# A change to a kernel

A Trainium2 kernel in raw Bass. Each change is traced through the code before it is run; then its result is given, and at the end why.

## The inputs

From the reference program:

~~~python
D_MODEL = 1024
BATCH = 1
SEQ = 256
DEPTH = 2
N_MIXERS = 2
N_HGRN_LAYERS = (DEPTH + 1) // 2
N_DSA_LAYERS = DEPTH // 2
HGRN_EXPAND = 128
HGRN_HEADS = D_MODEL // HGRN_EXPAND
HGRN_DK = HGRN_EXPAND
HGRN_DV = D_MODEL // HGRN_HEADS
HGRN_CHUNK = 32
ATT_HEADS = 16
ATT_HEAD_DIM = D_MODEL // ATT_HEADS
ATT_KV_HEADS = 2
ATT_GROUP = ATT_HEADS // ATT_KV_HEADS
IDX_HEADS = 8
IDX_HEAD_DIM = 64
TOPK_MAX = 256
Q_BLOCK = 128
DSA_SPLITS = (ATT_HEADS * ATT_HEAD_DIM, ATT_KV_HEADS * ATT_HEAD_DIM, ATT_KV_HEADS * ATT_HEAD_DIM,
              IDX_HEADS * IDX_HEAD_DIM, IDX_HEAD_DIM, IDX_HEADS)
DSA_IN_WIDTH = sum(DSA_SPLITS)
REL_BUCKETS = 32
REL_MAX_DIST = 128
D_FF = 2816
CONV_WIDTH = 3
EPS = 1e-6
NEG_BIG = -1e30
TINY = 1e-30
N_A_LAYERS = DEPTH // 2
N_B_LAYERS = DEPTH - N_A_LAYERS
CHUNK = 128
GMLP_HALF = 2 * D_MODEL
GMLP_GROUPS = 16
GMLP_GROUP_DIM = GMLP_HALF // GMLP_GROUPS
N_HEADS = 8
QK_NOPE = 128
QK_ROPE = 64
V_DIM = 128
KV_RANK = 256
Q_RANK = 512
def setup_inputs(seed=0):
    out = dict(first_inputs(seed))
    for name, value in second_inputs(seed + 1).items():
        if name != "x":
            out[name + "_2"] = value
    return out
def setup_inputs(seed=0):
    import zlib
    import numpy as np
    out = dict(_drawn_inputs(seed))
    spreads = {}
    factors = {'ffn_conv_b': 2.789,
     'ffn_post_g_2': 3.678,
     'mix_pre_g_2': 2.957,
     'gmlp_ln_g_2': 6.76,
     'gmlp_ln_b_2': 6.932,
     'gmlp_b_s_2': 4.459,
     'kv_norm_g_2': 4.174,
     'kv_a_norm_g_2': 4.549,
     'mla_q_norm_g_2': 8.0}
    for name, (base, spread) in spreads.items():
        noise = np.random.default_rng([zlib.crc32(name.encode()), seed]).standard_normal(out[name].shape)
        drawn = base * np.exp(spread * noise) if base else spread * noise
        out[name] = __import__('jax').numpy.asarray(drawn.astype(out[name].dtype))
    for name, factor in factors.items():
        out[name] = (out[name] * factor).astype(out[name].dtype)
    return out
~~~

## The kernel

This version passes the check below. Parts that the changes do not touch are left out, as marked.

~~~python
from contextlib import ExitStack
import numpy as np
import concourse.bass as bass
from concourse import mybir
ALU = mybir.AluOpType
ACT = mybir.ActivationFunctionType
F32 = mybir.dt.float32
F32R = mybir.dt.float32r
I32 = mybir.dt.int32
AX_X = mybir.AxisListType.X
P = 128
L = 256
TB = L // P
D = 1024
KT = D // P
FF = 2816
NF = FF // P
RING = 6
HI_AHEAD = 4
AHEAD = 3
CHUNK = 1024
FFN_CHUNKS = 3 * NF
HG = 8
LEVELS = [0, 1, 2, 4, 8, 16, 32, 64, 128]
NH_A, NH_M = 16, 8
# ... lines 26 to 31 left out
ATT_W = P + L
# ... lines 33 to 35 left out
VROW = {}
# ... lines 37 to 42 left out
CC = {}
# ... lines 44 to 73 left out
    b = np.where(n < half, n, np.minimum(large, BUCKETS - 1))
    return [int(np.argmax(b == k)) for k in range(BUCKETS)] + [L]
# ... lines 76 to 88 stand in the diff
        v = lambda s, o: s.rearrange("p (k m) -> p k m", k=KT)[:, :, o:o + 64]
        return [(lambda s: v(s, 0), w[:, :, a:a + 64]), (lambda s: v(s, 64), w[:, :, a:a + 64])]
    def rows(w, r, a=0):
        return [(lambda s: s, w[r * P:(r + 1) * P, a:a + CHUNK])]
    chunks = []
    start = {}
    def phase(name, lst):
        start[name] = len(chunks)
        chunks.extend(lst)
    def ffn(name):
        start[name] = len(chunks)
# ... lines 100 to 110 stand in the diff
          + [rows(T["gmlp_w_in_2"][0], k, 2048 + hf * D) for hf in range(2) for k in range(8)]
          + [rows(T["gmlp_w_out_2"][0], k) for k in range(16)])
    ffn("ffn3")
# ... lines 114 to 120 stand in the diff
    for n in range(4):
        off = 0 if n < 2 else P
# ... lines 123 to 125 left out
    m0 = start["mla"] + 4
# ... lines 127 to 136 left out
    with ExitStack() as ctx:
# ... lines 138 to 144 left out
        x_hi = sb("x_hi", [P, KT, L], F32R)
        x_lo = sb("x_lo", [P, KT, L], F32R)
        h_hi = sb("h_hi", [P, 2, L], F32R)
        h_lo = sb("h_lo", [P, 2, L], F32R)
        H = sb("H", [P, KT, L])
        SQ = sb("SQ", [P, KT, L])
# ... lines 151 to 163 left out
        ones = sb("ones", [P, L])
        eps6 = sb("eps6", [P, 1])
# ... lines 166 to 171 left out
        ps = ctx.enter_context(nc.psum_tensor("ps", [P, 8, 512], F32))
        toe_dram = nc.dram_tensor("toe_dram", [NH_A, ATT_W], F32).ap()
        def cut(at, *shape):
            n = int(np.prod(shape))
            v = A[:, at:at + n]
            if len(shape) == 2:
                return v.rearrange("p (a b) -> p a b", a=shape[0])
            if len(shape) == 3:
                return v.rearrange("p (a b c) -> p a b c", a=shape[0], b=shape[1])
            return v
        K1 = 1024
        lf, kk, qq, bb = (cut(2 * n * K1, 8, L) for n in range(4))
        Vh, Gh, Z0 = cut(8 * K1, 2, D), cut(10 * K1, 8, L), cut(12 * K1, 8, L)
        Pd, P01 = cut(14 * K1, 2, 8, P), cut(16 * K1, 8, P)
        Z = [Z0, SQ[:, :, :]]
        toe = cut(0, NH_A, L)
        qA, kA, kI = cut(4 * K1, 8, L), cut(6 * K1, 2, L), cut(6 * K1 + 512, L)
        qI = cut(7 * K1, 4, L)
        vA = cut(8 * K1, 2, P)
        wI = cut(8 * K1 + 256, 2, 8)
        IS = cut(8 * K1 + 512, ATT_W)
        maskA = cut(9 * K1, ATT_W)
        m8 = cut(9 * K1 + 384, 2, 8)
        rl = cut(9 * K1 + 400, ATT_W)
# ... lines 196 to 204 stand in the diff
        bsB = cut(8 * K1, G2, P)
        lnsum, lnst = cut(16 * K1, 2, 4), cut(16 * K1 + 16, 2, 8)
        junk = SQ[:, :, :].rearrange("p a b -> p (a b)")
        kn, vm = cut(0, 8, L), cut(2 * K1, 2, D)
        kr = cut(4 * K1, L)
        cA = cut(4 * K1 + 256, 4, L)
        qn = cut(6 * K1, 8, L)
        qr = cut(8 * K1, 4, L)
        rtmp = cut(9 * K1, 3, L)
        c_ident = col(cst, CC["ident"], P)
        c_caus = col(cst, CC["causal"], ATT_W)
# ... lines 216 to 220 left out
        vcol = lambda name, j: vec[:, VROW[name] + j:VROW[name] + j + 1]
        acc = ps[:, 4:8, :].rearrange("p b (t l) -> p (b t) l", t=2)
        landed = [sem(f"landed{n}") for n in range(RING)]
        hi_done = sem("hi_done")
        lo_done = sem("lo_done")
        used = sem("used")
        chain = sem("chain")
# ... lines 228 to 230 left out
        def S(name):
            if name not in sems:
                sems[name] = sem(name)
            return sems[name]
        chain_n = [0]
        a_chain_n = [0]
        def linked(dve, ins):
            chain_n[0] += 1
            ins.then_inc(chain, 1)
            dve.wait_ge(chain, chain_n[0])
# ... lines 241 to 262 left out
        def load(sp, c, srcs, n=0, c0=None):
            c0 = c if c0 is None else c0
            s = c0 % RING
            if c0 >= RING:
                sp.wait_ge(lo_done, c - RING + 1)
# ... lines 268 to 271 left out
        def split_hi(act, c0, n=0):
            if c0 >= TOTAL:
                return
            s = c0 % RING
            act.wait_ge(landed[s], lands(c0) + 16 * n)
            if c0 >= RING:
                act.wait_ge(used, c0 - RING + 1 + RING * n)
            nc.scalar.activation(w_hi[:, s, :], raw[:, s, :], ACT.Copy).then_inc(hi_done, 1)
        def split_lo(dve, c0, n=0):
            if c0 >= TOTAL:
                return
            s = c0 % RING
            dve.wait_ge(hi_done, c0 + 1 + RING * n)
            nc.vector.tensor_tensor(w_lo[:, s, :], raw[:, s, :], w_hi[:, s, :].bitcast(F32), ALU.subtract)\
                .then_inc(lo_done, 1)
# ... lines 287 to 292 left out
        def feat_tile(pe, o, c0, m0=0, K=KT, n=0, x_wait=None, xk=0):
            s = c0 % RING
            whi, wlo = wv(s, K)
            for k in range(K):
                if x_wait is not None:
                    pe.wait_ge(*norm("x_lo_done", x_wait, k + 1))
                last = mm3(pe, o, whi[:, k, m0:m0 + P], wlo[:, k, m0:m0 + P], x_hi[:, xk + k, :], x_lo[:, xk + k, :],
                           k == 0, k == K - 1)
            return last
# ... lines 302 to 310 left out
        def down_rows(pe, c0, hi, lo, first, last):
            s = c0 % RING
            for j in range(KT):
                m = slice(j * P, j * P + P)
                mm = mm3(pe, acc[:, j, :], w_hi[:, s, m], w_lo[:, s, m], hi, lo, first and j % 2 == 0, last, group=False)
            return mm
# ... lines 317 to 337 left out
        def act_root(act, n, src, width, dst=None, eps=None):
            act.wait_ge(*norm("sum_done", n, 1))
            nc.scalar.activation((RT if dst is None else dst)[:, :], src, ACT.Sqrt, bias=(eps6 if eps is None else eps)[:, 0:1],
                                 scale=1.0 / width).then_inc(S("root_done"), 1)
# ... lines 342 to 376 left out
        FN = [f"ffn{f}" for f in range(6)]
# ... lines 378 to 439 left out
        def ffn_act(act, f):
# ... lines 441 to 446 left out
            def it(i, n, i0):
# ... lines 448 to 450 left out
                if conv:
# ... lines 452 to 454 left out
                    nc.scalar.activation(ga[:, :], gs[:, par, :], ACT.Identity, scale=conv_col(2, f, i),
                                         bias=conv_col("b", f, i)).then_inc(S("gate_tap"), 1)
# ... lines 457 to 462 left out
                if conv:
                    act.wait_ge(*tile("up_read", f, i + 1))
                    nc.scalar.activation(ua[:, :], us[:, :], ACT.Identity, scale=conv_col(2, f, NF + i),
                                         bias=conv_col("b", f, NF + i)).then_inc(S("up_tap"), 1)
# ... lines 467 to 563 left out
        def ffn_dve(dve, f):
            dve_recip(dve, FN[f], R)
            (conv_dve if f < 2 else plain_dve)(dve, f)
            dve.wait_ge(used, start[FN[f]] + 64)
# ... lines 568 to 591 left out
        def hgrn_pe(pe):
# ... lines 593 to 606 left out
            for t in range(16):
                pe.wait_ge(lo_done, c0 + t + 1)
                if t >= 4:
                    pe.wait_ge(S("hg_fq"), t - 3)
                feat_tile(pe, ps[:, t % 4, 0:L], c0 + t, x_wait="hg" if t == 0 else None).then_inc(used, 1)
                if t == 0:
                    pe.wait_ge(S("ones"), 1)
# ... lines 614 to 628 left out
            for l in range(1, 9):
                for c in (14 + 2 * l, 15 + 2 * l):
                    pe.wait_ge(lo_done, c0 + c + 1)
# ... lines 632 to 635 left out
                    else:
# ... lines 637 to 640 left out
                        feat_tile(pe, ps[:, t % 4, 0:L], c0 + c).then_inc(used, 1)
                if l == 5:
                    pe.wait_ge(S("hg_v"), 4)
                scores(l)
# ... lines 645 to 668 stand in the diff
            act.dma_start(pos_i[:, :], T["positions_2"].broadcast_to([P, L])).then_inc(S("in_pos"), 16)
            for c in range(HI_AHEAD):
                split_hi(act, c)
            act.wait_ge(S("vec_ps"), 1)
            a_linked(act, nc.scalar.activation(vec[:, :], ps[:, 0, :], ACT.Copy))
            for b in range(4):
                act.wait_ge(S("x_ps"), b + 1)
                nc.scalar.activation(H[:, 2 * b:2 * b + 2, :].rearrange("p a l -> p (a l)"), ps[:, 1 + b, :], ACT.Copy)\
# ... lines 677 to 681 left out
            nc.scalar.activation(lbt[:, 1, :], lbt[:, 0, :], ACT.Exp).then_inc(S("lb_e"), 1)
# ... lines 683 to 685 left out
            for t in range(16):
                split_hi(act, c0 + t + HI_AHEAD)
                if t == 8:
                    act.wait_ge(S("hg_fq"), 8)
                    flat = lambda v: v.rearrange("p a l -> p (a l)")
                    nc.scalar.activation(flat(bb), flat(lf), ACT.Sigmoid).then_inc(S("hg_sig"), 1)
                    nc.scalar.activation(flat(kk), flat(lf), ACT.Sigmoid, scale=-1.0).then_inc(S("hg_sig"), 1)
                if t == 10:
                    act.wait_ge(S("hg_fg"), 1)
                    nc.scalar.activation(flat(lf), flat(bb), ACT.Ln).then_inc(S("hg_ln"), 1)
                    nc.scalar.activation(flat(Z0), flat(Z0), ACT.Ln).then_inc(S("hg_ln"), 1)
            def exp(l):
                act.wait_ge(S("hg_sub"), l)
                nc.scalar.activation(flat(Z[l % 2]), flat(Z[l % 2]), ACT.Exp).then_inc(S("hg_exp"), 1)
            exp(1)
            for l in range(1, 9):
# ... lines 702 to 705 left out
                if l == 4:
                    act.wait_ge(used, c0 + 24)
                    act.wait_ge(S("hg_tok"), 1)
                    for b in range(4):
                        nc.scalar.activation(Vh[:, b // 2, (b % 2) * 512:(b % 2) * 512 + 512], ps[:, 4 + b, :], ACT.Copy,
                                             scale=r_tok[:, b // 2:b // 2 + 1]).then_inc(S("hg_v"), 1)
            for hg in range(2):
                act.wait_ge(S("hg_sc"), 33 + hg)
                nc.scalar.activation(P01[:, 4 * hg:4 * hg + 4, :].rearrange("p a l -> p (a l)"), ps[:, 4 + hg, :], ACT.Copy)\
# ... lines 715 to 733 stand in the diff
        TWO_PI_B = float(np.float32(2 * np.pi - 6.28125) // np.float32(2 ** -20) * 2 ** -20)
        TWO_PI_C = float(2 * np.pi - TWO_PI_A - TWO_PI_B)
        ROUND = 12582912.0
        def rope_angles(dve):
            dve.wait_ge(S("in_pos"), 16)
            linked(dve, nc.vector.tensor_copy(gs[:, 0, :], pos_i[:, :]))
            dve.wait_ge(S("in_cst"), 16)
            linked(dve, nc.vector.tensor_scalar(gs[:, 0, :], gs[:, 0, :], c_invf, None, ALU.mult))
# ... lines 742 to 751 left out
        def hgrn_dve(dve):
            flat = lambda v: v.rearrange("p a l -> p (a l)")
# ... lines 754 to 758 left out
            nc.vector.tensor_tensor(lbt[:, 0, :], vec[:, lb0:lb0 + KT], vec[:, lb0:lb0 + KT], ALU.subtract).then_inc(S("lb_z"), 1)
# ... lines 760 to 767 left out
            for t in range(16):
# ... lines 769 to 774 left out
                if t == 9:
                    dve.wait_ge(S("hg_sig"), 2)
                    base = chain_n[0]
                    for j in range(8):
                        nc.vector.tensor_scalar(bb[:, j, :], bb[:, j, :], lbt[:, 3, j:j + 1], lbt[:, 2, j:j + 1], ALU.mult, ALU.add)\
                            .then_inc(chain, 1)
                        nc.vector.tensor_scalar(kk[:, j, :], kk[:, j, :], lbt[:, 3, j:j + 1], None, ALU.mult).then_inc(chain, 1)
                    chain_n[0] += 16
                    dve.wait_ge(chain, base + 16)
                    linked(dve, nc.vector.tensor_scalar(flat(Z0), flat(bb), 1e-30, 2.0 ** 60, ALU.max, ALU.mult))
                    linked(dve, nc.vector.tensor_scalar(flat(Z0), flat(Z0), 1.0, None, ALU.min))
                    nc.vector.tensor_scalar(flat(bb), flat(bb), 2.0 ** -60, None, ALU.max).then_inc(S("hg_fg"), 1)
# ... lines 787 to 793 left out
            def sub(l):
# ... lines 795 to 800 left out
                nc.vector.tensor_tensor(zz[:, :, 1, :], b[:, :, 1, :], ref, ALU.subtract).then_inc(chain, 1)
                nc.vector.tensor_tensor(zz[:, :, 0, :], ref, b[:, :, 0, :], ALU.subtract).then_inc(S("hg_sub"), 1)
                chain_n[0] += 1
                dve.wait_ge(chain, chain_n[0])
            def mult(l):
# ... lines 806 to 809 left out
                nc.vector.tensor_tensor(zz[:, :, 1, :], zz[:, :, 1, :], v(qq)[:, :, 1, :], ALU.mult).then_inc(chain, 1)
                chain_n[0] += 1
                dve.wait_ge(chain, chain_n[0])
# ... lines 813 to 821 left out
            for l in range(1, 9):
# ... lines 823 to 829 left out
                split_lo(dve, cb + AHEAD)
                if l >= 5:
                    for c in (ca, cb):
# ... lines 833 to 942 stand in the diff
            c0 = start["dsa"]
            for t in range(7):
                pe.wait_ge(lo_done, c0 + t + 1)
                if t >= 4:
                    pe.wait_ge(S("ds_f"), t - 3)
                feat_tile(pe, ps[:, t % 4, 0:L], c0 + t, x_wait="ds" if t == 0 else None).then_inc(used, 1)
# ... lines 949 to 952 left out
            for c, n, bank in ((7, P, 4), (8, IDX_H, 5)):
                pe.wait_ge(lo_done, c0 + c + 1)
# ... lines 955 to 969 left out
            for j in range(8):
                pe.wait_ge(lo_done, c0 + 10 + j)
                pe.wait_ge(S("ds_vw") if j < 4 else S("ds_q"), 2 if j < 4 else j - 3)
                feat_tile(pe, ps[:, 4 + j % 4, 0:L], c0 + 9 + j).then_inc(used, 1)
            pe.wait_ge(S("ds_q"), 8)
            pe.wait_ge(S("ds_rl"), 8)
            def logits(h, o):
                q = slice(64 * (h % 2), 64 * (h % 2) + 64)
# ... lines 978 to 990 stand in the diff
            act_root(act, "ds", ps[:, 7, 0:L], D)
            for t in range(9):
                split_hi(act, c0 + t + HI_AHEAD)
            for h in range(IDX_H):
                act.wait_ge(S("ds_dot"), h + 1)
                if h >= 2:
                    act.wait_ge(S("ds_is"), h - 1)
# ... lines 998 to 1006 stand in the diff
            dve_recip(dve, "ds", R)
            dst = [kA[:, 0, :], kA[:, 1, :], kI] + [qI[:, j, :] for j in range(4)]
            for t in range(7):
                split_lo(dve, c0 + t + AHEAD)
# ... lines 1011 to 1026 left out
            for h in range(IDX_H):
                dve.wait_ge(S("ds_rl"), h + 1)
                r = (rl, rl2)[h % 2]
                for tb, w in ((0, slice(0, P)), (1, slice(P, ATT_W))):
                    x = nc.vector.scalar_tensor_tensor(IS[:, w], r[:, w], wI[:, tb, h:h + 1], (IS if h else c_caus)[:, w],
                                                       ALU.mult, ALU.add)
                    x.then_inc(S("ds_is") if tb else chain, 1)
                chain_n[0] += 1
                dve.wait_ge(chain, chain_n[0])
                dve.wait_ge(S("ds_is"), h + 1)
            for j in range(8):
                split_lo(dve, c0 + 9 + j + AHEAD)
                for tb, w in ((0, slice(0, P)), (1, slice(P, ATT_W))):
                    linked(dve, nc.vector.max(m8[:, tb, :], IS[:, w]))
                    linked(dve, nc.vector.match_replace(IS[:, w], m8[:, tb, :], IS[:, w], TAKEN))
                dve.wait_ge(used, c0 + 10 + j)
                nc.vector.tensor_tensor(qA[:, j, :], ps[:, 4 + j % 4, 0:L], R[:, :], ALU.mult).then_inc(S("ds_q"), 1)
            linked(dve, nc.vector.tensor_scalar(maskA, IS, TAKEN / 2, NEG, ALU.is_gt, ALU.mult))
            nc.vector.tensor_tensor(maskA, maskA, c_caus, ALU.add).then_inc(S("ds_mask"), 1)
# ... lines 1046 to 1057 stand in the diff
            for h in range(NH_A):
                if h >= 2:
                    pool.wait_ge(S("da_lsb"), h - 1)
                nc.gpsimd.tensor_tensor(comb[:, h % 2, 0:P], toe[:, h, P - 1::-1], maskA[:, 0:P], ALU.add)
                nc.gpsimd.tensor_tensor(comb[:, h % 2, P:ATT_W], toe[:, h, ::-1], maskA[:, P:ATT_W], ALU.add)\
# ... lines 1063 to 1073 left out
        def gmlp_pe(pe):
            c0 = start["gmlp"]
            for t in range(16):
                pe.wait_ge(lo_done, c0 + t + 1)
                if t >= 4:
                    pe.wait_ge(S("gm_us"), t - 3)
                feat_tile(pe, ps[:, t % 4, 0:L], c0 + t, x_wait="gm" if t == 0 else None).then_inc(used, 1)
# ... lines 1081 to 1092 left out
            for hf in range(2):
                if hf:
                    pe.wait_ge(S("gm_us"), 16)
                for k in range(KT):
                    c = c0 + 16 + 8 * hf + k
                    pe.wait_ge(lo_done, c + 1)
                    tok_rows(pe, 4 - 4 * hf, c, k, KT).then_inc(used, 1)
            pe.wait_ge(S("gm_v"), 8)
            for g in range(G2 + 1):
# ... lines 1102 to 1110 left out
                if g > 0:
                    k = g - 1
                    pe.wait_ge(lo_done, c0 + 33 + k)
                    pe.wait_ge(S("gm_glo"), k + 1)
                    down_rows(pe, c0 + 32 + k, x_hi[:, k % KT, :], x_lo[:, k % KT, :], k == 0, k == G2 - 1).then_inc(used, 1)
            pe_sum(pe, "gp", ps[:, 0, 0:L])
        def gmlp_act(act):
# ... lines 1118 to 1130 left out
            for hf in range(2):
# ... lines 1132 to 1134 left out
                for tb in range(TB):
                    for q in range(2):
                        nc.scalar.activation(V2[:, tb, hf * D + q * 512:hf * D + q * 512 + 512], ps[:, 4 - 4 * hf + 2 * tb + q, :],
                                             ACT.Gelu_apprx_tanh, scale=r_tok[:, tb:tb + 1],
                                             accum_out=lnsum[:, tb, 2 * hf + q:2 * hf + q + 1]).then_inc(S("gm_v"), 1)
# ... lines 1140 to 1228 left out
        def kv_pe(pe):
# ... lines 1230 to 1238 left out
            for h in range(NH_M):
                c = c0 + 3 + h // 4
                if h % 4 == 0:
                    pe.wait_ge(lo_done, c + 1)
# ... lines 1243 to 1246 left out
                mm = feat_tile(pe, ps[:, h % 4, 0:L], c, m0=(h % 4) * P, K=2, x_wait="kc" if h == 0 else None)
# ... lines 1248 to 1255 left out
            for n in range(2):
                c = c0 + 5 + n
                pe.wait_ge(lo_done, c + 1)
# ... lines 1259 to 1265 left out
        def kv_act(act):
# ... lines 1267 to 1275 left out
            for n in range(2):
                split_hi(act, c0 + 5 + n + HI_AHEAD)
                act.wait_ge(used, c0 + 6 + n)
                for tb in range(TB):
                    nc.scalar.activation(vm[:, tb, n * 512:n * 512 + 512], ps[:, 4 + 2 * n + tb, :], ACT.Copy,
                                         scale=r2_tok[:, tb:tb + 1]).then_inc(S("kv_v"), 1)
# ... lines 1282 to 1302 left out
        def mla_pe(pe):
            c0 = start["mla"]
            for t in range(4):
                pe.wait_ge(lo_done, c0 + t + 1)
                feat_tile(pe, ps[:, t, 0:L], c0 + t, x_wait="ml" if t == 0 else None).then_inc(used, 1)
# ... lines 1308 to 1311 left out
            for t in range(12):
                c = c0 + 4 + t // 2
                if t % 2 == 0:
                    pe.wait_ge(lo_done, c + 1)
                if t >= 4:
                    pe.wait_ge(S("ml_q"), t - 3)
                mm = feat_tile(pe, ps[:, t % 4, 0:L], c, m0=(t % 2) * P, K=4, x_wait="mq" if t == 0 else None)
# ... lines 1319 to 1322 left out
            def logits(h, o):
                q = slice(64 * (h % 2), 64 * (h % 2) + 64)
                for out, t, s in ((o[:, 0:P], slice(0, P), slice(0, P)), (o[:, P:ATT_W], slice(P, L), slice(0, L))):
# ... lines 1326 to 1336 stand in the diff
            act_pre_split(act, "ml", S("h9"), lambda j: ("mix_pre_g_2", 8 + j), c0)
            act_root(act, "ml", ps[:, 7, 0:L], D)
            for t in range(4):
                split_hi(act, c0 + t + HI_AHEAD)
# ... lines 1341 to 1349 stand in the diff
            dve_pre_split(dve, "ml", S("h9"), lambda j: ("mix_pre_g_2", 8 + j))
            dve_recip(dve, "ml", R)
            for t in range(4):
                split_lo(dve, c0 + t + AHEAD)
# ... lines 1354 to 1357 left out
            for t in range(12):
                if t % 2 == 0:
                    split_lo(dve, c0 + 4 + t // 2 + AHEAD)
# ... lines 1361 to 1363 left out
                x = nc.vector.tensor_tensor(qn[:, t, :] if t < 8 else qr[:, t - 8, :], ps[:, t % 4, 0:L], R2[:, :], ALU.mult)
                x.then_inc(S("ml_q") if t < 8 else S("ml_rin"), 1)
# ... lines 1366 to 1374 stand in the diff
        vec_loads = []
        for name, n in VECS:
            ap = T[name]
# ... lines 1378 to 1413 left out
        def _(pool):
# ... lines 1415 to 1418 left out
            pool.dma_start(toe_b[:, 0:BUCKETS], T["rel_bias"].rearrange("k h -> h k"), allow_slow_non_contiguous=True).then_inc(S("in_rel"), 16)
            nc.gpsimd.memset(eps6[:, :], 1e-6)
            nc.gpsimd.memset(eps5[:, :], 1e-5)
            nc.gpsimd.memset(ones[:, :], 1.0).then_inc(S("ones"), 1)
            pool_pre(pool, "hg", H0)
            nc.gpsimd.memset(Pd.rearrange("p a b c -> p (a b c)"), 0.0).then_inc(S("pd_zero"), 1)
            pool.wait_ge(S("in_rel"), 16)
            for b in range(BUCKETS):
                lo, hi = edges[b], edges[b + 1]
                u0, u1 = P - 1 + lo if b else 0, P - 1 + hi + (b == BUCKETS - 1)
                nc.gpsimd.tensor_copy(toe_r[:, u0:u1], toe_b[:, b:b + 1].broadcast_to([NH_A, u1 - u0])).then_inc(S("toe_r"), 1)
# ... lines 1430 to 1440 left out
            pool.dma_start(WS, T["gmlp_w_s_2"][0].rearrange("g t c -> t g c")).then_inc(S("in_ws"), 16)
            pool.dma_start(lng, T["gmlp_ln_g_2"].broadcast_to([P, 2048])).then_inc(S("in_ln"), 16)
            pool.dma_start(lnb, T["gmlp_ln_b_2"].broadcast_to([P, 2048])).then_inc(S("in_ln"), 16)
# ... lines 1444 to 1454 left out
        def _(act):
# ... lines 1456 to 1477 left out
            for b in range(4):
                act.wait_ge(S("o_ps"), b + 1)
                ob = A[:, (b // 2) * D + (b % 2) * 512:(b // 2) * D + (b % 2) * 512 + 512]
                nc.scalar.activation(ob, ps[:, 4 + b, :], ACT.Copy).then_inc(S("o_sb"), 2)
        @block.vector
        def _(dve):
# ... lines 1484 to 1494 stand in the diff
            dve_post(dve, "p2", lambda j: ("ffn_post_g_2", j), 0.5, S("h6"))
            gmlp_dve(dve)
# ... lines 1497 to 1553 left out
~~~

## The check

Each version is built for the chip and then run in the instruction-level simulator with its race detector on. The run must end, and the outputs must be finite and agree with the reference within bounds. A version can fail by a data race, a semaphore race, a deadlock, NaN or inf, wrong values, a read of memory that it has not written, or a refusal by the build. The simulator fills memory that was never written with NaN and refuses most reads of bytes that still belong to an earlier tile.

## Change 1, to the kernel above

~~~diff
--- before.py
+++ after.py
@@ -76,13 +76,12 @@
 def two_blocks_kernel(nc, T, out):
     col = lambda ap, a, n: ap[:, a:a + n]
     kpn = lambda ap: ap.rearrange("(k p) n -> p k n", p=P)
-    hg_in, hg_out = kpn(T["hgrn_w_in"][0]), kpn(T["hgrn_w_out"][0])
-    ds_in, ds_out = kpn(T["dsa_w_in"][0]), kpn(T["dsa_w_out"][0])
+    hg_in = kpn(T["hgrn_w_in"][0])
+    ds_in = kpn(T["dsa_w_in"][0])
     gm_in = kpn(T["gmlp_w_in_2"][0])
     dkv, dq = kpn(T["w_dkv_2"]), kpn(T["mla_w_dq_2"][0])
     ukv = kpn(T["w_ukv_2"]).rearrange("p k (h w) -> p k h w", h=NH_M)
     uq = kpn(T["mla_w_uq_2"][0]).rearrange("p k (h w) -> p k h w", h=NH_M)
-    w_o = kpn(T["mla_w_o_2"][0])
     def feat(w, a, n=P):
         return [(lambda s: s.rearrange("p (k m) -> p k m", k=KT)[:, :, 0:n], w[:, :, a:a + n])]
     def twice(w, a):
@@ -100,11 +99,11 @@
         chunks.extend([None] * FFN_CHUNKS)
     phase("hgrn", [feat(hg_in, D + j * P) for j in range(8)] + [feat(hg_in, j * P) for j in range(8)]
           + [rows(T["hgrn_w_in"][0], k, 2 * D) for k in range(8)] + [feat(hg_in, 3 * D + j * P) for j in range(8)]
-          + [feat(hg_out, j * P) for j in range(8)])
+          + [rows(T["hgrn_w_out"][0], k) for k in range(8)])
     ffn("ffn0")
     phase("dsa", [twice(ds_in, D), twice(ds_in, D + 64), twice(ds_in, 1792)]
           + [feat(ds_in, 1280 + j * P) for j in range(4)] + [feat(ds_in, 1152), feat(ds_in, 1856, 8)]
-          + [feat(ds_in, j * P) for j in range(8)] + [feat(ds_out, j * P) for j in range(8)])
+          + [feat(ds_in, j * P) for j in range(8)] + [rows(T["dsa_w_out"][0], k) for k in range(8)])
     ffn("ffn1")
     ffn("ffn2")
     phase("gmlp", [feat(gm_in, j * P) for j in range(16)]
@@ -114,7 +113,7 @@
     phase("kv", [feat(dkv, 0), feat(dkv, P), twice(dkv, 256)]
           + [[(lambda s: s.rearrange("p (k h m) -> p k h m", k=2, h=4), None, hh)] for hh in range(4)])
     ffn("ffn4")
-    phase("mla", [feat(dq, j * P) for j in range(4)] + [None] * 6 + [feat(w_o, j * P) for j in range(8)])
+    phase("mla", [feat(dq, j * P) for j in range(4)] + [None] * 6 + [rows(T["mla_w_o_2"][0], k) for k in range(8)])
     ffn("ffn5")
     TOTAL = len(chunks)
     kv0 = start["kv"] + 3
@@ -196,9 +195,10 @@
         rl2 = cut(10 * K1, ATT_W)
         comb = cut(10 * K1 + 400, 2, ATT_W)
         lg = cut(12 * K1, 2, ATT_W)
-        pr = cut(13 * K1, 2, ATT_W)
-        pT = cut(14 * K1, 2, ATT_W)
-        st = cut(15 * K1, 2, 8)
+        pr = cut(12 * K1 + 2 * ATT_W, 4, ATT_W)
+        pT = cut(12 * K1 + 6 * ATT_W, 2, ATT_W)
+        st = cut(12 * K1 + 8 * ATT_W, 4, 8)
+        oS = cut(16 * K1 - 2 * L, 2, L)
         U, V2 = cut(0, G2, L), cut(4 * K1, 2, 2048)
         WS, WST = cut(8 * K1, G2, P), cut(10 * K1, G2, P)
         lng, lnb = cut(12 * K1, 2048), cut(14 * K1, 2048)
@@ -645,24 +645,30 @@
             pe.wait_ge(S("hg_g"), 8)
             pe.wait_ge(S("hg_p01"), 2)
             pe.wait_ge(S("hg_pred"), 32)
-            for hd in range(HG):
-                o = ps[:, hd // 2, (hd % 2) * L:(hd % 2) * L + L]
-                v = lambda tb: Vh[:, tb, hd * P:hd * P + P]
-                pe.matmul(o[:, 0:P], v(0), Pd[:, 0, hd, :], start=True, stop=True)
-                pe.matmul(o[:, P:L], v(0), P01[:, hd, :], start=True, stop=False)
-                mm = pe.matmul(o[:, P:L], v(1), Pd[:, 1, hd, :], start=False, stop=True)
-                if hd % 2:
+            for b in range(4 + 2):
+                if b < 4:
+                    if b >= 2:
+                        pe.wait_ge(S("hg_onorm"), b - 1)
+                    for hd in (2 * b, 2 * b + 1):
+                        o = ps[:, b % 2, (hd % 2) * L:(hd % 2) * L + L]
+                        v = lambda tb: Vh[:, tb, hd * P:hd * P + P]
+                        pe.matmul(o[:, 0:P], v(0), Pd[:, 0, hd, :], start=True, stop=True)
+                        pe.matmul(o[:, P:L], v(0), P01[:, hd, :], start=True, stop=False)
+                        mm = pe.matmul(o[:, P:L], v(1), Pd[:, 1, hd, :], start=False, stop=True)
                     mm.then_inc(S("hg_o"), 1)
-            for b in range(4):
-                pe.wait_ge(S("hg_osq"), b + 1)
-                mm = pe.matmul(ps[:, 4 + b, :], ones[:, 0:P], SQ[:, 2 * b:2 * b + 2, :], start=True, stop=True)
-                mm.then_inc(S("hg_oss"), 1)
-            pe.wait_ge(S("hg_oxlo"), 4)
-            for j in range(KT):
-                pe.wait_ge(lo_done, c0 + 33 + j)
-                if j >= 4:
-                    pe.wait_ge(S("h1"), j - 3)
-                feat_tile(pe, ps[:, j % 4, 0:L], c0 + 32 + j).then_inc(used, 1)
+                g = b - 1
+                if 0 <= g < 4:
+                    pe.wait_ge(S("hg_osq"), g + 1)
+                    if g >= 2:
+                        pe.wait_ge(S("hg_ort"), g - 1)
+                    pe.matmul(ps[:, 2 + g % 2, :], ones[:, 0:P], SQ[:, 2 * g:2 * g + 2, :], start=True, stop=True)\
+                        .then_inc(S("hg_oss"), 1)
+                g = b - 2
+                if g >= 0:
+                    pe.wait_ge(S("hg_oxlo"), g + 1)
+                    for j in (2 * g, 2 * g + 1):
+                        pe.wait_ge(lo_done, c0 + 33 + j)
+                        down_rows(pe, c0 + 32 + j, x_hi[:, j, :], x_lo[:, j, :], j == 0, j == KT - 1).then_inc(used, 1)
         def hgrn_act(act):
             act.dma_start(cst[:, :], T["constants"]).then_inc(S("in_cst"), 16)
             act.dma_start(xt, T["x"][0].rearrange("(b p) d -> p b d", p=P)).then_inc(S("in_x"), 16)
@@ -715,19 +721,21 @@
                     .then_inc(S("hg_p01"), 1)
             act.wait_ge(S("hg_g"), 8)
             nc.scalar.activation(flat(Gh), flat(Gh), ACT.Silu).then_inc(S("hg_silu"), 1)
-            for b in range(4):
-                act.wait_ge(S("hg_o"), b + 1)
-                nc.scalar.activation(SQ[:, 2 * b:2 * b + 2, :].rearrange("p a l -> p (a l)"), ps[:, b, :], ACT.Square)\
-                    .then_inc(S("hg_osq"), 1)
-            for b in range(4):
-                act.wait_ge(S("hg_oss"), b + 1)
-                nc.scalar.activation(Z0[:, 2 * b:2 * b + 2, :].rearrange("p a l -> p (a l)"), ps[:, 4 + b, :], ACT.Sqrt,
-                                     bias=eps6[:, 0:1], scale=1.0 / P).then_inc(S("hg_ort"), 1)
-            for b in range(4):
-                act.wait_ge(S("hg_out"), b + 1)
-                nc.scalar.activation(x_hi[:, 2 * b:2 * b + 2, :], lf[:, 2 * b:2 * b + 2, :], ACT.Copy).then_inc(S("hg_oxhi"), 1)
-            for j in range(KT):
-                split_hi(act, c0 + 32 + j + HI_AHEAD)
+            for b in range(4 + 2):
+                if b < 4:
+                    act.wait_ge(S("hg_o"), b + 1)
+                    nc.scalar.activation(flat(SQ[:, 2 * b:2 * b + 2, :]), ps[:, b % 2, :], ACT.Square).then_inc(S("hg_osq"), 1)
+                g = b - 1
+                if 0 <= g < 4:
+                    act.wait_ge(S("hg_oss"), g + 1)
+                    nc.scalar.activation(flat(Z0[:, 2 * g:2 * g + 2, :]), ps[:, 2 + g % 2, :], ACT.Sqrt,
+                                         bias=eps6[:, 0:1], scale=1.0 / P).then_inc(S("hg_ort"), 1)
+                g = b - 2
+                if g >= 0:
+                    act.wait_ge(S("hg_out"), g + 1)
+                    nc.scalar.activation(x_hi[:, 2 * g:2 * g + 2, :], lf[:, 2 * g:2 * g + 2, :], ACT.Copy).then_inc(S("hg_oxhi"), 1)
+                    for j in (2 * g, 2 * g + 1):
+                        split_hi(act, c0 + 32 + j + HI_AHEAD)
         pos_i = sb("pos_i", [P, L], I32)
         HALF_PI = float(np.pi / 2)
         TWO_PI_A = 6.28125
@@ -833,110 +841,128 @@
                         dve.wait_ge(used, c + 1)
                         t = c - c0 - 24
                         nc.vector.tensor_tensor(Gh[:, t, :], ps[:, t % 4, 0:L], R[:, :], ALU.mult).then_inc(S("hg_g"), 1)
-            for b in range(4):
+            for b in range(4 + 1):
                 two = slice(2 * b, 2 * b + 2)
-                dve.wait_ge(S("hg_ort"), b + 1)
-                linked(dve, nc.vector.reciprocal(flat(Z0[:, two, :]), flat(Z0[:, two, :])))
-                linked(dve, nc.vector.scalar_tensor_tensor(flat(Z0[:, two, :]), ps[:, b, :], vcol("hgrn_gate_norm", 0),
-                                                           flat(Z0[:, two, :]), ALU.mult, ALU.mult))
-                dve.wait_ge(S("hg_silu"), 1)
-                nc.vector.tensor_tensor(lf[:, two, :], Z0[:, two, :], Gh[:, two, :], ALU.mult).then_inc(S("hg_out"), 1)
-            for b in range(4):
-                two = slice(2 * b, 2 * b + 2)
-                dve.wait_ge(S("hg_oxhi"), b + 1)
-                nc.vector.tensor_tensor(x_lo[:, two, :], lf[:, two, :], x_hi[:, two, :].bitcast(F32), ALU.subtract)\
-                    .then_inc(S("hg_oxlo"), 1)
-            for j in range(KT):
-                split_lo(dve, c0 + 32 + j + AHEAD)
-                dve.wait_ge(used, c0 + 33 + j)
-                nc.vector.tensor_tensor(H[:, j, :], H[:, j, :], ps[:, j % 4, 0:L], ALU.add).then_inc(S("h1"), 1)
-            dve.wait_ge(S("h1"), KT)
+                if b < 4:
+                    dve.wait_ge(S("hg_ort"), b + 1)
+                    linked(dve, nc.vector.reciprocal(flat(Z0[:, two, :]), flat(Z0[:, two, :])))
+                    nc.vector.scalar_tensor_tensor(flat(Z0[:, two, :]), ps[:, b % 2, :], vcol("hgrn_gate_norm", 0),
+                                                   flat(Z0[:, two, :]), ALU.mult, ALU.mult).then_inc(S("hg_onorm"), 1)
+                    dve.wait_ge(S("hg_onorm"), b + 1)
+                    dve.wait_ge(S("hg_silu"), 1)
+                    nc.vector.tensor_tensor(lf[:, two, :], Z0[:, two, :], Gh[:, two, :], ALU.mult).then_inc(S("hg_out"), 1)
+                if b >= 1:
+                    g = b - 1
+                    two = slice(2 * g, 2 * g + 2)
+                    dve.wait_ge(S("hg_oxhi"), b)
+                    nc.vector.tensor_tensor(x_lo[:, two, :], lf[:, two, :], x_hi[:, two, :].bitcast(F32), ALU.subtract)\
+                        .then_inc(S("hg_oxlo"), 1)
+                    for j in (2 * g, 2 * g + 1):
+                        split_lo(dve, c0 + 32 + j + AHEAD)
+            dve_residual(dve, c0 + 40, S("h1"))
         def scans(dve, keep):
             base = chain_n[0]
             for hd in range(HG):
                 nc.vector.tensor_tensor_scan(bb[:, hd, :], keep, lf[:, hd, :], 0.0, ALU.mult, ALU.add).then_inc(chain, 1)
             chain_n[0] += HG
             dve.wait_ge(chain, base + HG)
-        def dve_residual(dve, f, h_sem):
-            dve.wait_ge(used, start[FN[f]] + FFN_CHUNKS)
+        def dve_residual(dve, end, h_sem):
+            dve.wait_ge(used, end)
             for b in range(4):
                 nc.vector.tensor_tensor(H[:, 2 * b:2 * b + 2, :], H[:, 2 * b:2 * b + 2, :],
                                         acc[:, 2 * b:2 * b + 2, :], ALU.add).then_inc(h_sem, 2)
             dve.wait_ge(h_sem, KT)
-        def att_pe(pe, n, NH, per, logits, value):
-            for h in range(NH + 2):
+        def att_pe(pe, n, NH, per, c_out, logits, value):
+            for h in range(NH + 5):
                 if h < NH:
                     if h >= 2:
                         pe.wait_ge(S(f"{n}_lsb"), h - 1)
                     logits(h, ps[:, h % 2, 0:ATT_W]).then_inc(S(f"{n}_lps"), 1)
-                g = h - 1
+                g = h - 2
                 if 0 <= g < NH:
-                    pe.wait_ge(S(f"{n}_pn"), g + 1)
-                    if g >= 2:
-                        pe.wait_ge(S(f"{n}_pt"), g - 1)
+                    pe.wait_ge(S(f"{n}_pn"), 2 * g + 2)
+                    if g >= 1:
+                        pe.wait_ge(S(f"{n}_pt"), g)
                     for m in range(3):
-                        mm = pe.transpose(ps[:, 2 + g % 2, m * P:m * P + P], pr[:, g % 2, m * P:m * P + P], c_ident)
+                        mm = pe.transpose(ps[:, 2, m * P:m * P + P], pr[:, g % 4, m * P:m * P + P], c_ident)
                     mm.then_inc(S(f"{n}_tps"), 1)
-                g = h - 2
+                g = h - 5
+                if 0 <= g < NH and g % per == per - 1:
+                    t = g // per
+                    pe.wait_ge(lo_done, c_out + t + 1)
+                    pe.wait_ge(S(f"{n}_xlo"), t + 1)
+                    down_rows(pe, c_out + t, x_hi[:, t, :], x_lo[:, t, :], t == 0, t == KT - 1).then_inc(used, 1)
+                g = h - 3
                 if 0 <= g < NH:
                     pe.wait_ge(S(f"{n}_pt"), g + 1)
                     t = g // per
-                    if g % per == 0 and t >= 2:
-                        pe.wait_ge(S(f"{n}_xlo"), t - 1)
+                    if g % per == 0 and t >= 1:
+                        pe.wait_ge(S(f"{n}_osb"), t)
                     w = P // per
                     p0 = (g % per) * w
-                    o = ps[p0:p0 + w, 4 + t % 2, :]
+                    o = ps[p0:p0 + w, 3, 0:L]
                     v = lambda tb: value(g, tb)
                     pe.matmul(o[:, 0:P], v(0), pT[:, g % 2, 0:P], start=True, stop=True)
                     pe.matmul(o[:, P:L], v(0), pT[:, g % 2, P:L], start=True, stop=False)
                     mm = pe.matmul(o[:, P:L], v(1), pT[:, g % 2, L:L + P], start=False, stop=True)
                     if g % per == per - 1:
                         mm.then_inc(S(f"{n}_ops"), 1)
-        def att_act(act, n, NH, per):
-            for h in range(NH + 3):
-                if h < NH:
-                    act.wait_ge(S(f"{n}_mx"), h + 1)
-                    if h >= 2:
-                        act.wait_ge(S(f"{n}_tps"), h - 1)
-                    s_ = st[:, h % 2, :]
-                    nc.scalar.activation(pr[:, h % 2, 0:P], lg[:, h % 2, 0:P], ACT.Exp, bias=s_[:, 2:3],
-                                         accum_out=s_[:, 4:5]).then_inc(S(f"{n}_exp"), 1)
-                    nc.scalar.activation(pr[:, h % 2, P:ATT_W], lg[:, h % 2, P:ATT_W], ACT.Exp, bias=s_[:, 3:4],
-                                         accum_out=s_[:, 5:6]).then_inc(S(f"{n}_exp"), 1)
-                g = h - 1
-                if 0 <= g < NH:
-                    act.wait_ge(S(f"{n}_tps"), g + 1)
-                    nc.scalar.activation(pT[:, g % 2, :], ps[:, 2 + g % 2, 0:ATT_W], ACT.Copy).then_inc(S(f"{n}_pt"), 1)
-                g = h - 3
+        def att_act(act, n, NH, per, c_out):
+            for h in range(NH + 5):
+                g = h - 4
                 if 0 <= g < NH and g % per == per - 1:
                     t = g // per
                     act.wait_ge(S(f"{n}_ops"), t + 1)
-                    nc.scalar.activation(x_hi[:, t, :], ps[:, 4 + t % 2, 0:L], ACT.Copy).then_inc(S(f"{n}_xhi"), 1)
-        def att_dve(dve, n, NH, per, scale, bias):
-            for h in range(NH + 4):
+                    if t >= 2:
+                        act.wait_ge(S(f"{n}_xlo"), t - 1)
+                    nc.scalar.activation(oS[:, t % 2, :], ps[:, 3, 0:L], ACT.Copy).then_inc(S(f"{n}_osb"), 1)
+                if h < NH:
+                    act.wait_ge(S(f"{n}_mn"), 2 * h + 2)
+                    if h >= 4:
+                        act.wait_ge(S(f"{n}_tps"), h - 3)
+                    s_ = st[:, h % 4, :]
+                    nc.scalar.activation(pr[:, h % 4, 0:P], lg[:, h % 2, 0:P], ACT.Exp, bias=s_[:, 0:1], scale=-1.0,
+                                         accum_out=s_[:, 2:3]).then_inc(S(f"{n}_exp"), 1)
+                    nc.scalar.activation(pr[:, h % 4, P:ATT_W], lg[:, h % 2, P:ATT_W], ACT.Exp, bias=s_[:, 1:2], scale=-1.0,
+                                         accum_out=s_[:, 3:4]).then_inc(S(f"{n}_exp"), 1)
+                g = h - 2
+                if 0 <= g < NH:
+                    act.wait_ge(S(f"{n}_tps"), g + 1)
+                    nc.scalar.activation(pT[:, g % 2, :], ps[:, 2, 0:ATT_W], ACT.Copy).then_inc(S(f"{n}_pt"), 1)
+                g = h - 4
+                if 0 <= g < NH and g % per == per - 1:
+                    t = g // per
+                    act.wait_ge(S(f"{n}_osb"), t + 1)
+                    nc.scalar.activation(x_hi[:, t, :], oS[:, t % 2, :], ACT.Copy).then_inc(S(f"{n}_xhi"), 1)
+                    split_hi(act, c_out + t + HI_AHEAD)
+        def att_dve(dve, n, NH, per, c_out, scale, bias):
+            for h in range(NH + 5):
+                g = h - 2
+                if 0 <= g < NH:
+                    s_ = st[:, g % 4, :]
+                    dve.wait_ge(S(f"{n}_exp"), 2 * g + 2)
+                    nc.vector.reciprocal(s_[:, 4:6], s_[:, 2:4]).then_inc(S(f"{n}_rc"), 1)
                 if h < NH:
                     dve.wait_ge(S(f"{n}_lps"), h + 1)
-                    nc.vector.scalar_tensor_tensor(lg[:, h % 2, :], ps[:, h % 2, 0:ATT_W], scale, bias(dve, h),
-                                                   ALU.mult, ALU.add).then_inc(S(f"{n}_lsb"), 1)
+                    nc.vector.scalar_tensor_tensor(lg[:, h % 2, :], ps[:, h % 2, 0:ATT_W], -scale, bias(dve, h),
+                                                   ALU.mult, ALU.subtract).then_inc(S(f"{n}_lsb"), 1)
+                if 0 <= g < NH:
+                    dve.wait_ge(S(f"{n}_rc"), g + 1)
+                    nc.vector.tensor_scalar(pr[:, g % 4, 0:P], pr[:, g % 4, 0:P], s_[:, 4:5], None, ALU.mult)\
+                        .then_inc(S(f"{n}_pn"), 1)
+                    nc.vector.tensor_scalar(pr[:, g % 4, P:ATT_W], pr[:, g % 4, P:ATT_W], s_[:, 5:6], None, ALU.mult)\
+                        .then_inc(S(f"{n}_pn"), 1)
+                if h < NH:
                     dve.wait_ge(S(f"{n}_lsb"), h + 1)
-                    s_ = st[:, h % 2, :]
-                    nc.vector.reduce_max(s_[:, 0:1], lg[:, h % 2, 0:P], AX_X).then_inc(chain, 1)
-                    chain_n[0] += 1
-                    linked(dve, nc.vector.reduce_max(s_[:, 1:2], lg[:, h % 2, P:ATT_W], AX_X))
-                    nc.vector.tensor_scalar(s_[:, 2:4], s_[:, 0:2], -1.0, None, ALU.mult).then_inc(S(f"{n}_mx"), 1)
-                g = h - 1
-                if 0 <= g < NH:
-                    dve.wait_ge(S(f"{n}_exp"), 2 * g + 2)
-                    s_ = st[:, g % 2, :]
-                    linked(dve, nc.vector.reciprocal(s_[:, 6:8], s_[:, 4:6]))
-                    linked(dve, nc.vector.tensor_scalar(pr[:, g % 2, 0:P], pr[:, g % 2, 0:P], s_[:, 6:7], None, ALU.mult))
-                    nc.vector.tensor_scalar(pr[:, g % 2, P:ATT_W], pr[:, g % 2, P:ATT_W], s_[:, 7:8], None, ALU.mult)\
-                        .then_inc(S(f"{n}_pn"), 1)
-                g = h - 3
+                    s_ = st[:, h % 4, :]
+                    nc.vector.tensor_reduce(s_[:, 0:1], lg[:, h % 2, 0:P], axis=AX_X, op=ALU.min).then_inc(S(f"{n}_mn"), 1)
+                    nc.vector.tensor_reduce(s_[:, 1:2], lg[:, h % 2, P:ATT_W], axis=AX_X, op=ALU.min).then_inc(S(f"{n}_mn"), 1)
+                g = h - 4
                 if 0 <= g < NH and g % per == per - 1:
                     t = g // per
+                    split_lo(dve, c_out + t + AHEAD)
                     dve.wait_ge(S(f"{n}_xhi"), t + 1)
-                    nc.vector.tensor_tensor(x_lo[:, t, :], ps[:, 4 + t % 2, 0:L], x_hi[:, t, :].bitcast(F32), ALU.subtract)\
+                    nc.vector.tensor_tensor(x_lo[:, t, :], oS[:, t % 2, :], x_hi[:, t, :].bitcast(F32), ALU.subtract)\
                         .then_inc(S(f"{n}_xlo"), 1)
         W_SCALE = float(IDX_H ** -0.5 * 64 ** -0.5)
         def dsa_pe(pe):
@@ -978,13 +1004,7 @@
                 k = kA[q, h // 8, :]
                 pe.matmul(o[:, 0:P], qA[q, h // 2, 0:P], k[:, 0:P], start=True, stop=True)
                 return pe.matmul(o[:, P:ATT_W], qA[q, h // 2, P:L], k, start=True, stop=True)
-            att_pe(pe, "da", NH_A, 2, logits, lambda h, tb: vA[:, tb, 64 * (h // 8):64 * (h // 8) + 64])
-            pe.wait_ge(S("da_xlo"), 8)
-            for j in range(KT):
-                pe.wait_ge(lo_done, c0 + 18 + j)
-                if j >= 4:
-                    pe.wait_ge(S("h3"), j - 3)
-                feat_tile(pe, ps[:, j % 4, 0:L], c0 + 17 + j).then_inc(used, 1)
+            att_pe(pe, "da", NH_A, 2, c0 + 17, logits, lambda h, tb: vA[:, tb, 64 * (h // 8):64 * (h // 8) + 64])
         def dsa_act(act):
             c0 = start["dsa"]
             act_pre_split(act, "ds", S("h2"), lambda j: ("attn_norm", 8 + j), c0)
@@ -998,9 +1018,7 @@
                 nc.scalar.activation((rl, rl2)[h % 2], ps[:, h % 4, 0:ATT_W], ACT.Relu).then_inc(S("ds_rl"), 1)
             for j in range(8):
                 split_hi(act, c0 + 9 + j + HI_AHEAD)
-            att_act(act, "da", NH_A, 2)
-            for j in range(KT):
-                split_hi(act, c0 + 17 + j + HI_AHEAD)
+            att_act(act, "da", NH_A, 2, c0 + 17)
         def dsa_dve(dve):
             c0 = start["dsa"]
             dve_pre_split(dve, "ds", S("h2"), lambda j: ("attn_norm", 8 + j))
@@ -1046,12 +1064,8 @@
             def bias(dve, h):
                 dve.wait_ge(S("ds_comb"), h + 1)
                 return comb[:, h % 2, :]
-            att_dve(dve, "da", NH_A, 2, 64 ** -0.5, bias)
-            for j in range(KT):
-                split_lo(dve, c0 + 17 + j + AHEAD)
-                dve.wait_ge(used, c0 + 18 + j)
-                nc.vector.tensor_tensor(H[:, j, :], H[:, j, :], ps[:, j % 4, 0:L], ALU.add).then_inc(S("h3"), 1)
-            dve.wait_ge(S("h3"), KT)
+            att_dve(dve, "da", NH_A, 2, c0 + 17, 64 ** -0.5, bias)
+            dve_residual(dve, c0 + 25, S("h3"))
         def dsa_pool(pool):
             pool.wait_ge(S("ds_mask"), 1)
             pool.wait_ge(S("in_toe"), 16)
@@ -1326,11 +1340,7 @@
                     pe.matmul(out, qn[:, h, t], kn[:, h, s], start=True, stop=False)
                     mm = pe.matmul(out, qr[q, h // 2, t], kr[q, s], start=False, stop=True)
                 return mm
-            att_pe(pe, "ma", NH_M, 1, logits, lambda h, tb: vm[:, tb, h * P:h * P + P])
-            pe.wait_ge(S("ma_xlo"), 8)
-            for j in range(KT):
-                pe.wait_ge(lo_done, c0 + 11 + j)
-                feat_tile(pe, acc[:, j, :], c0 + 10 + j).then_inc(used, 1)
+            att_pe(pe, "ma", NH_M, 1, c0 + 10, logits, lambda h, tb: vm[:, tb, h * P:h * P + P])
             pe_sum(pe, "mp", ps[:, 0, 0:L])
         def mla_act(act):
             c0 = start["mla"]
@@ -1341,9 +1351,7 @@
             act_inner(act, "mq", 4, 512, "mla_q_norm_g_2", c0 + 4)
             for n in range(6):
                 split_hi(act, c0 + 4 + n + HI_AHEAD)
-            att_act(act, "ma", NH_M, 1)
-            for j in range(KT):
-                split_hi(act, c0 + 10 + j + HI_AHEAD)
+            att_act(act, "ma", NH_M, 1, c0 + 10)
             act_post(act, "mp", used, c0 + 18)
         def mla_dve(dve):
             c0 = start["mla"]
@@ -1366,9 +1374,7 @@
             for i in range(4):
                 dve.wait_ge(S("ml_rin"), i + 1)
                 dve_rope(dve, "ml", i, qr[:, i, :], 4 + i)
-            att_dve(dve, "ma", NH_M, 1, 192 ** -0.5, lambda dve, h: c_caus)
-            for j in range(KT):
-                split_lo(dve, c0 + 10 + j + AHEAD)
+            att_dve(dve, "ma", NH_M, 1, c0 + 10, 192 ** -0.5, lambda dve, h: c_caus)
             dve_post(dve, "mp", lambda j: ("mix_post_g_2", 8 + j), 1.0, S("h10"))
         VDMAS = [0]
         vec_src = {"ffn_conv_w": "l t (n p) -> (l t n) p"}
@@ -1484,11 +1490,11 @@
             hgrn_dve(dve)
             dve_pre_split(dve, "ffn0", S("h1"), lambda j: ("ffn_norm", j))
             ffn_dve(dve, 0)
-            dve_residual(dve, 0, S("h2"))
+            dve_residual(dve, start["ffn0"] + FFN_CHUNKS, S("h2"))
             dsa_dve(dve)
             dve_pre_split(dve, "ffn1", S("h3"), lambda j: ("ffn_norm", 8 + j))
             ffn_dve(dve, 1)
-            dve_residual(dve, 1, S("h4"))
+            dve_residual(dve, start["ffn1"] + FFN_CHUNKS, S("h4"))
             mid_dve(dve)
             dve_pre_split(dve, "ffn2", S("h5"), lambda j: ("ffn_pre_g_2", j))
             ffn_dve(dve, 2)
~~~

### Trace

1. Hunks in order.
- Header: `hg_out`, `ds_out` and `w_o` go. The three output projections are loaded with `rows(...)` instead of `feat(...)`, 8 chunks each as before.
- Arena: `pr` and `st` get 4 slots, `pT` moves, `oS` is new, all in `A`.
- HGRN tail on PE, ACT and DVE: rolled over four head pairs. Outputs use banks 0/1, sums of squares banks 2/3, projection `acc` (banks 4–7). New semaphore `hg_onorm`; `hg_oxlo` is now waited per pair.
- `dve_residual` takes an end count.
- `att_*`: deeper pipeline, banks 0/1 logits, 2 transposes, 3 values, 4–7 projection. `mx` becomes `mn`; `rc` and `osb` are new.
- DSA and MLA: separate projection loops removed, call sites changed.

2. Arena offsets, in elements. `lg` 12288–13056; `pr` 13056 + 1536 = 14592; `pT` 14592 + 768 = 15360; `st` 15360 + 32 = 15392; `oS` 15872–16384. Below them `comb` ends at 11408. Nothing overlaps, and all of it lies below `P01`'s end at 17408. One place stays open: `lng` and `lnb` (12288–16384) are DMA targets of the pool. Its waits before those loads are in lines 1430–1440, left out. If they wait for something earlier than the last `oS` read, `lnb` would hit `oS`; the printed lines do not show it.

3. Does the projection still compute the same product? `rows(w, k)` puts input rows k·128+p on partitions and 1024 output columns on the free axis. `down_rows` uses `w_hi[:, s, m]` as stationary and `x_hi[:, j, :]` as moving, giving output feature block j' in `acc[:, j', :]`, summed over the eight chunks. That is the right contraction. For DSA, heads 2t and 2t+1 sit on partitions 0–63 and 64–127 of `x_hi[:, t]`, matching rows of `dsa_w_out`. The start flag is `first and j % 2 == 0`: two blocks share a bank, and the even one clears the bits. The PSUM page of the Trainium skill says a start clears the whole bank's bits and a later flagless write overwrites where clear, so the odd block starts correctly.

4. HGRN PE: is `hg_o` raised once per pair? The kept line `mm.then_inc(S("hg_o"), 1)` now sits at the level of the `for hd` loop, so 1 per b. ACT waits `b + 1`. It agrees.

5. HGRN banks. At b=2 PE rewrites bank 0; its readers are the Square of pair 0 (PE waited `hg_osq` 1 at b=1) and the DVE multiply (`hg_onorm` 1). At b=3, bank 1 has `hg_onorm` 2. Sum bank 2 at g=2 waits `hg_ort` 1, bank 3 at g=3 waits 2. ACT's Square and DVE's multiply of one bank are ordered through `hg_oss` and `hg_ort`. `acc` is first written after `hg_p01`, `hg_pred` and `hg_g`. No pair is left unordered here.

6. HGRN deadlock, ring of 6.
- PE b=2, j=0,1 need `lo_done` c0+33, c0+34; AHEAD 3 already gave c0+35. They need `hg_oxlo` 1, which DVE gives at b=1 after `hg_ort` 2 and `hg_oxhi` 1. ACT gives both at its b=2, after `hg_o` 3, which needs only `hg_onorm` 1.
- ACT b=2 splits c0+36, c0+37, needing `used` c0+31, c0+32: gate chunks, done.
- ACT b=3 splits c0+38, c0+39, needing `used` c0+33, c0+34: PE j=0,1, done at b=2.
- DVE b=2 splits low c0+37, c0+38 after `hi_done` c0+39, given. PE j=3 needs c0+36, given at DVE b=1.
- Last: ACT b=5 splits c0+42, c0+43 with `used` c0+38, PE j=5 at b=4. PE j=7 needs `lo_done` c0+40, given at DVE b=3.
It runs to the end; `dve_residual(dve, c0 + 40, ...)` then sees the full count.

7. Residual into the next norm. `h1` and `h3` now rise by 2 while DVE reads banks 4–7. Would the next sum matmul land in a bank DVE is still reading? The ffn sum bank and `act_pre_split` are left out. The `h2` residual feeds DSA's sum in bank 7 with the same increments, but that does not establish the ffn bank. It remains unresolved.

8. Attention arithmetic. `lg = ps·(-scale) - bias`, the negated logit. Its minimum is minus the maximum, and `Exp(-lg + min)` equals exp(x − max). Sums in `st` 2:4, reciprocals 4:6; slices in `pr` agree. PSUM is one operand of the DVE op, `bias` in SBUF is the other: legal. Both min results are waited through `mn` 2h+2.

9. Attention reuse. `lg[h % 2]`: DVE at h first waits `exp` 2(h−2)+2. `pr[h % 4]`: ACT waits `tps` h−3, so transpose h−4 is finished. `st[h % 4]` is rewritten four heads later, after the same `exp` wait; reciprocals are read after the `rc` wait. `pT[g % 2]`: `tps` g+1 comes from PE iteration g+2, while value g−2 ran in iteration g+1; matmuls complete in program order by the TensorE page. Bank 2: transpose g waits `pt` g. Bank 3: a new t waits `osb` t. `oS[t % 2]`: ACT waits `xlo` t−1, covering t−2, and waits its own `osb` before reading it back. That closes the slots listed here.

10. Attention deadlock, MLA (per 1, tighter), middle trip h=6.
- PE: logits 6 wait `lsb` 5; transpose 4 waits `pn` 10, given in DVE 6 after `exp` 10; down 1 waits `xlo` 2, from DVE 5 via `xhi` 2 in ACT 5; value 3 waits `pt` 4 (ACT 5) and `osb` 3, which ACT 6 gives first, on `ops` 3 from PE 5.
- ACT 6: exp 6 waits `mn` 14 from DVE 6; copy 4 waits `tps` 5, issued before down and value in PE 6; then x_hi 2 and split c_out+6, `used` c_out+1, which is down 0 in PE 5.
- DVE 6 low-splits c_out+5 after `hi_done` c_out+6, from ACT 5.
First trips have no g. Last: PE h=12 runs down 7 with `xlo` 8 from DVE 11; ACT's x_hi 7 is at 11. For DSA, value g=2t waits `osb` t from ACT iteration 2t+3, at its head, on `ops` t from PE 2t+2; it closes too.

11. Earlier tenants of the banks. DSA: `ds_rl` 8 frees 0–3 and `ds_q` 8 frees 4–7 before `att_pe`. MLA: DVE's reads of the query tiles precede `pn` in its order, freeing 2 and 3; acc follows `xlo`. `act_post` still waits c0+18, equal to 8 chunks from c0+10. All `dve_residual` calls shown use the new argument.

12. Weighing: no printed line gives a certain fault. The riskiest new access is `oS` and bank 3 being reused by value t, closed by `pe.wait_ge(S(f"{n}_osb"), t)` and the `xlo` wait. Unseen pool waits against `oS`, and the ffn sum bank, leave some chance of a data race. The forecast is a pass.

Verdict before the run: it passes the check (chance of passing: 80 in 100).

### Result

The version passed the check.

## Why change 1 passed

A near version failed with a data race:

~~~text
PsumBankConflict: PSUM bank conflict (core 0): Activation READ(ps) and the earlier PE WRITE(ps) both use PSUM bank 3, partitions 0-31, and nothing orders them: the earlier instruction is PE instruction #3165 and engine Activation is only synchronized with PE instructions through #3162.
Prior Instruction I-8226 :  PE Matmult out=[dt.float32@ps_set+1920:[[4096, 64], [1, 128]]] in=[dt.float32@A_set+14848:[[17408, 128], [1, 128]], dt.float32@A_set+8320:[[17408, 128], [1, 64]]] start_tensor_calc=False stop_tensor_calc=True tile_size=(128, 64) tile_position=(0, 0) 
[cut]
~~~

From that version to this one:

~~~diff
--- before.py
+++ after.py
@@ -199,4 +199,5 @@
         pT = cut(12 * K1 + 6 * ATT_W, 2, ATT_W)
         st = cut(12 * K1 + 8 * ATT_W, 4, 8)
+        oS = cut(16 * K1 - 2 * L, 2, L)
         U, V2 = cut(0, G2, L), cut(4 * K1, 2, 2048)
         WS, WST = cut(8 * K1, G2, P), cut(10 * K1, G2, P)
@@ -896,9 +897,9 @@
                     pe.wait_ge(S(f"{n}_pt"), g + 1)
                     t = g // per
-                    if g % per == 0 and t >= 2:
-                        pe.wait_ge(S(f"{n}_xlo"), t - 1)
+                    if g % per == 0 and t >= 1:
+                        pe.wait_ge(S(f"{n}_osb"), t)
                     w = P // per
                     p0 = (g % per) * w
-                    o = ps[p0:p0 + w, 3, (t % 2) * L:(t % 2) * L + L]
+                    o = ps[p0:p0 + w, 3, 0:L]
                     v = lambda tb: value(g, tb)
                     pe.matmul(o[:, 0:P], v(0), pT[:, g % 2, 0:P], start=True, stop=True)
@@ -907,8 +908,13 @@
                     if g % per == per - 1:
                         mm.then_inc(S(f"{n}_ops"), 1)
-        def out_place(t):
-            return ps[:, 3, (t % 2) * L:(t % 2) * L + L]
         def att_act(act, n, NH, per, c_out):
             for h in range(NH + 5):
+                g = h - 4
+                if 0 <= g < NH and g % per == per - 1:
+                    t = g // per
+                    act.wait_ge(S(f"{n}_ops"), t + 1)
+                    if t >= 2:
+                        act.wait_ge(S(f"{n}_xlo"), t - 1)
+                    nc.scalar.activation(oS[:, t % 2, :], ps[:, 3, 0:L], ACT.Copy).then_inc(S(f"{n}_osb"), 1)
                 if h < NH:
                     act.wait_ge(S(f"{n}_mn"), 2 * h + 2)
@@ -927,6 +933,6 @@
                 if 0 <= g < NH and g % per == per - 1:
                     t = g // per
-                    act.wait_ge(S(f"{n}_ops"), t + 1)
-                    nc.scalar.activation(x_hi[:, t, :], out_place(t), ACT.Copy).then_inc(S(f"{n}_xhi"), 1)
+                    act.wait_ge(S(f"{n}_osb"), t + 1)
+                    nc.scalar.activation(x_hi[:, t, :], oS[:, t % 2, :], ACT.Copy).then_inc(S(f"{n}_xhi"), 1)
                     split_hi(act, c_out + t + HI_AHEAD)
         def att_dve(dve, n, NH, per, c_out, scale, bias):
@@ -957,5 +963,5 @@
                     split_lo(dve, c_out + t + AHEAD)
                     dve.wait_ge(S(f"{n}_xhi"), t + 1)
-                    nc.vector.tensor_tensor(x_lo[:, t, :], out_place(t), x_hi[:, t, :].bitcast(F32), ALU.subtract)\
+                    nc.vector.tensor_tensor(x_lo[:, t, :], oS[:, t % 2, :], x_hi[:, t, :].bitcast(F32), ALU.subtract)\
                         .then_inc(S(f"{n}_xlo"), 1)
         W_SCALE = float(IDX_H ** -0.5 * 64 ** -0.5)
~~~

The place most easily broken is PSUM bank 3, which collects every attention value block. PE writes it, and ACT and DVE once both read it.

The near version put blocks t and t+1 in two halves of that bank, `(t % 2) * L`, and PE waited only from `t >= 2`, on `xlo` t − 1. The message names PE's write at `ps_set+1920`. Bank 3 starts at 1536, so this is the odd half, columns P:L. The 64-column tile, and `A_set+14848` = `pT[:, 0, L:L + P]`, mark the first head of an odd t in DSA. The Activation read is likely the `x_hi` copy of block t − 1 from the other half: different columns, same bank and partitions 0-31.

The rule comes from the message and agrees with the PSUM page: two engines are kept apart by bank × quadrant, not by address.

In this version ACT copies the block to `oS` and raises `osb`, and `pe.wait_ge(S(f"{n}_osb"), t)` holds PE back from t = 1. `x_hi` and `x_lo` are then made from SBUF, so DVE no longer touches bank 3 in the attention loop. `oS[:, t % 2, :]` is protected by `act.wait_ge(S(f"{n}_xlo"), t - 1)`, which covers block t − 2. ACT takes the copy that PE waits for, that of block t − 1, at the head of trip 2t+3 in DSA (t+3 in MLA), on `ops` t from PE's trip before, so PE's wait cannot close a cycle.

On a chip. No chip run of this version is shown, and a pass in the simulator leaves that open.

The trace in hindsight. The forecast was right. Step 9 decided it: "a new t waits `osb` t", with ACT's `xlo` wait for the `oS` slot; step 10 shows that this wait cannot deadlock. The recount holds, including `st` ending at 15392, `oS` at 15872–16384, HGRN's `lo_done` c0+40, and MLA trip 6 with `pn` 10, `osb` 3 and `used` c_out+1. Two doubts rested on left-out lines: step 2, the pool's waits before loading `lnb` over `oS`, and step 7, the next norm's sum bank against `dve_residual`. The pass shows that the simulator found neither unordered; the printed lines still do not show which wait orders them.

To carry over. When a change packs two pipeline stages into halves of one PSUM bank, or reuses a bank per block, check that each writer waits for the reader of the whole bank × quadrant from the first reuse, and that the SBUF staging slot has its own wait.
